# A change to a kernel

A Trainium2 kernel in raw Bass. Each change is traced through the code before it is run; then its result is given, and at the end why.

## The inputs

From the reference program:

~~~python
D_MODEL = 1024
BATCH = 1
SEQ = 256
DEPTH = 2
GRID_W = 64
CTX_LEN = 256
NORM_EPS = 1e-6
N_MOD = 6
HEAD_DIM = 64
N_Q_HEADS = 8
N_KV_HEADS = 2
GROUP = N_Q_HEADS // N_KV_HEADS
ATTN_W = N_Q_HEADS * HEAD_DIM
KV_W = N_KV_HEADS * HEAD_DIM
Q_BLOCK = 128
ROPE_THETA = 10000.0
HYENA_W = D_MODEL // 4
HYENA_SHORT = 3
HYENA_BANDS = 16
HYENA_EMB = 1 + 2 * HYENA_BANDS
HYENA_FFN = 64
HYENA_FAST_DECAY = 0.3
HYENA_SLOW_DECAY = 1.5
HYENA_TARGET = 1e-2
CONF_W = D_MODEL // 4
CONF_K = 31
N_BRANCH = 3
K_OFF = ATTN_W
HY_OFF = K_OFF + 2 * KV_W
CF_OFF = HY_OFF + 3 * HYENA_W
G_OFF = CF_OFF + 2 * CONF_W
IN_W = G_OFF + N_BRANCH * D_MODEL
N_EXPERTS = 16
N_GROUPS = 4
TOPK_GROUPS = 1
TOP_K = 2
EXPERT_FF = D_MODEL // 2
kernel_name = "hybrid_gated_attn_hyena_conformer_moe"
F32 = jnp.float32
~~~

The reference program's inputs, by name, type and shape:

~~~text
x: float32 [1, 256, 1024]
c: float32 [1, 1024]
ctx: float32 [1, 256, 1024]
c_ctx: float32 [1024]
w_mod: float32 [2, 1024, 6144]
b_mod: float32 [2, 6144]
g_norm1: float32 [2, 1024]
g_norm2: float32 [2, 1024]
w_in: float32 [2, 1024, 5120]
q_norm: float32 [2, 64]
k_norm: float32 [2, 64]
hy_short_w: float32 [2, 3, 768]
hy_short_b: float32 [2, 768]
hy_w1: float32 [2, 33, 64]
hy_b1: float32 [2, 64]
hy_w2: float32 [2, 64, 64]
hy_b2: float32 [2, 64]
hy_w3: float32 [2, 64, 512]
hy_freq: float32 [2, 64]
hy_bias: float32 [2, 256]
cf_dw_w: float32 [2, 31, 256]
cf_dw_b: float32 [2, 256]
cf_ln_g: float32 [2, 256]
cf_ln_b: float32 [2, 256]
p_attn: float32 [2, 512, 1024]
p_hyena: float32 [2, 256, 1024]
p_conv: float32 [2, 256, 1024]
w_out: float32 [2, 1024, 1024]
w_router: float32 [1024, 16]
b_router: float32 [16]
w_exp_gate: float32 [2, 16, 1024, 512]
w_exp_up: float32 [2, 16, 1024, 512]
w_exp_down: float32 [2, 16, 512, 1024]
~~~

## The kernel

This version passes the check below. Parts that the changes do not touch are left out, as marked.

~~~python
import math
from contextlib import ExitStack
import numpy as np
import concourse.bass as bass
from concourse import mybir
TABLES, TABLE_COLS = {}, 0
for _name, _n in (("ident", 128), ("ones", 128), ("headmean", 128), ("before", 128), ("iota", 128), ("rot", 128),
                  ("headsum", 2), ("fold", 2), ("first", 36), ("cosT", 256), ("sinT", 256)):
    TABLES[_name] = (TABLE_COLS, _n)
    TABLE_COLS += -(-_n // 8) * 8
def shape_constants(seq, hyena_w):
    f = np.float32
# ... lines 13 to 15 left out
    row, col = (t // 64)[:, None] * inv, (t % 64)[:, None] * inv
# ... lines 17 to 29 left out
    feat = np.concatenate([tl, np.cos(fr * w), -np.sin(fr * w)], axis=-1)
    lo, hi = math.log(1e-2) / 1.5, math.log(1e-2) / 0.3
    deltas = np.tile(np.linspace(lo, hi, hyena_w), 2)
    decay = np.exp(-tl * np.abs(deltas))
    tile2 = lambda a: np.ascontiguousarray(a.reshape(2, 128, -1).transpose(1, 0, 2)).reshape(128, -1)
# ... lines 35 to 46 left out
    for name, (c, n) in TABLES.items():
        packed[:, c:c + n] = tables[name]
    return {
# ... lines 50 to 56 stand in the diff
    L, D = a["w_mod"].shape[0], a["w_mod"].shape[1]
    def blocks(w, n):
        k, cols = w.shape[1] // P, w.shape[2]
        return w.reshape(L, k, P, cols // n, n).transpose(0, 3, 2, 1, 4).reshape(L, cols // n, P, k * n)
    def rows(w):
        return w.reshape(L, -1, P)
    def short(w):
        return np.concatenate([w, np.zeros_like(w)], axis=1)[:, None, :]
# ... lines 65 to 83 left out
def hybrid_backbone(nc, A, out):
    f32, f32r, i32 = mybir.dt.float32, mybir.dt.float32r, mybir.dt.int32
    ALU, ACT, AX = mybir.AluOpType, mybir.ActivationFunctionType, mybir.AxisListType
    MUL, ADD, SUB = ALU.mult, ALU.add, ALU.subtract
    P = 128
    KT, TOK = A["xT"].shape[1], A["xT"].shape[2]
    SEQ, D = TOK // 2, KT * P
    DEPTH, NE, FF = A["expert"].shape[0], A["expert"].shape[1], D // 2
# ... lines 92 to 94 left out
    RING = 3
    BIG = 1.0e30
    NI = NE + (2 * TOK - 1) // P
    TWO_PI_HI, TWO_PI_LO, ROUND = 6.28125, 2 * math.pi - 6.28125, 1.5 * 2.0 ** 23
    PI = 3.1415925
    LAYER_SEMS = (
        "hn", "mean_sq", "root",
        "H_ok", "U", "Y", "aT", "a_hi", "a_lo", "act_a", "affin", "cf_mean", "cf_n", "cf_o",
# ... lines 103 to 115 stand in the diff
    for j in range(8):
        units += [("in", j), ("mod", 16 + j)]
    FIRST_GATE = len(units)
# ... lines 119 to 123 left out
    at = {u: n for n, u in enumerate(units)}
    n_tiles = {"mod": 1, "in": 2, "gate": 2, "proj_h": 8, "proj_a": 4, "proj_c": 8, "out": 2}
    first_tile, total = [], 0
    for kind, _ in units:
# ... lines 128 to 130 left out
        kind, j = units[n]
        if kind in ("in", "gate"):
# ... lines 133 to 143 left out
    with ctx:
        base = [-(-nc.sbuf_base // 64) * 64]
        LIMIT = nc.sbuf_usable_end
        def at_byte(name, shape, dt, off):
            size = 4 * int(np.prod(shape[1:]))
            assert off + size <= LIMIT, (name, off + size - LIMIT)
            return nc.alloc_sbuf_tensor_at(name, shape, dt, offset=off)
# ... lines 151 to 163 left out
        ident, ones, headmean, before, iota, rot, headsum, fold, first, cosT, sinT = (
# ... lines 165 to 175 left out
        CONV = region(4)
        conv = at_byte("conv", [P, 2, TOK], f32, CONV)
        R1, R2, R3, R4 = region(16), region(16), region(16), region(16)
        R5, R6, R7, R8 = region(8), region(8), region(8), region(8)
        R9, RK, RV = region(12), region(4), region(2)
        K = 1024
        xT = at_byte("xT", [P, KT, TOK], f32, R7)
        h_hi, h_lo = at_byte("h_hi", [P, KT, TOK], f32r, R1), at_byte("h_lo", [P, KT, TOK], f32r, R2)
# ... lines 184 to 193 left out
        feat = at_byte("feat", [33, SEQ], f32, CONV)
# ... lines 195 to 200 left out
        decay = at_byte("decay", [P, 2, 512], f32, R4)
# ... lines 202 to 223 left out
        oh_hi, oh_lo = at_byte("oh_hi", [P, 2, TOK], f32r, R7), at_byte("oh_lo", [P, 2, TOK], f32r, R7 + 4 * K)
        gsig = at_byte("gsig", [P, 2, TOK], f32, R3 + 12 * K)
        probs = at_byte("probs", [P, 3, 512], f32, R9)
        pT = at_byte("pT", [P, 3, 512], f32, R9 + 6 * K)
        oa_hi, oa_lo = at_byte("oa_hi", [P, 4, TOK], f32r, R5), at_byte("oa_lo", [P, 4, TOK], f32r, R6)
        csq = at_byte("csq", [P, 2, TOK], f32, R9)
# ... lines 230 to 253 stand in the diff
        yrow = at_byte("yrow", [P, D], f32, R6 + 4 * K)
        HU, EW, EP = UE // 2, 12, 6
        stage_b = at_byte("stage_b", [P, 4 * HU], f32, R3)
# ... lines 257 to 264 left out
        mask_sums = at_byte("mask_sums", [P, 5 * NE], f32, R9 + 11 * K)
        lgT = at_byte("lgT", [NE, TOK], f32, R9 + 9 * K)
        comb = at_byte("comb", [P, 2, D], f32, R3 + 8 * K)
# ... lines 268 to 273 stand in the diff
        numbers = sorted(x.num for x in sems.values())
        assert numbers == list(range(numbers[0], numbers[0] + len(numbers)))
        def sem(l, name):
            if name in LAYER_SEMS:
                return sems[name]
            if (l, name) not in sems:
                sems[l, name] = ctx.enter_context(nc.semaphore(f"{name}_{l}"))
            return sems[l, name]
        class Program:
            def __init__(self, eng, name):
                self.eng, self.steps, self.count = eng, sem("all", name), 0
            def step(self, ins):
                self.count += 1
                ins.then_inc(self.steps, 1)
            def sync(self):
                self.eng.wait_ge(self.steps, self.count)
            def then(self, ins):
                self.step(ins)
                self.sync()
# ... lines 293 to 297 left out
        def filter_loads(eng, l):
            def load(l, name, dst, src):
                eng.dma_start(dst, src).then_inc(sem(l, name), 16)
# ... lines 301 to 306 left out
        def _(sp):
            def load(l, name, dst, src):
                sp.dma_start(dst, src).then_inc(sem(l, name), 16)
            for l in range(DEPTH):
                def unit(l, n):
                    if n >= RING:
                        sp.wait_ge(sem(l, "hi"), n - RING + 1)
                        sp.wait_ge(sem(l, "lo"), n - RING + 1)
                    sp.dma_start(stage[n % RING][:, :], unit_source(l, n)).then_inc(sem("all", f"w{n % RING}"), 16)
                T = span(l)
                S = lambda name, l=l: sem(l, name)
                if l > 0:
                    sp.wait_ge(sem("all", "layer_done"), l)
                    sp.sem_inc(sem("all", "passed"), 1)
                    filter_loads(sp, l)
                for n in range(NU):
                    if l == 0 or n >= RING:
                        unit(l, n)
                    if n == RING - 1:
                        load(l, "fil2_in", decay[:, :, :], A["c_decay"])
# ... lines 327 to 336 stand in the diff
                        load(l, "tab_in", fwd[:, :, :, :], A["c_fwd"])
                        load(l, "tab_in", inv[:, :, :, :], A["c_inv"])
                sp.wait_ge(sem(l, "lo"), NU)
                def expert_unit(e, i, j):
                    sp.wait_ge(S("e_lo"), i * EW + j + 1)
                    if j == 8:
                        sp.sem_inc(sem("all", "passed"), 1)
                    src = A["expert"][l, bass.ds(e, 1), j, :, :].rearrange("a p n -> p (a n)")
                    sp.dma_start(estage(j), src).then_inc(S(f"ew{j}"), 16)
# ... lines 346 to 354 stand in the diff
                for j in range(6):
                    expert_unit(0, 0, j)
# ... lines 357 to 369 stand in the diff
                    for n in range(RING):
                        unit(l + 1, n)
                sp.sem_inc(sem("all", "engine_done"), 1)
                sp.wait_ge(sem("all", "layer_done"), l + 1)
            sp.wait_ge(sem("all", "rows_out"), 2 * 16)
        @block.gpsimd
        def _(pool):
            def load(l, name, dst, src):
                pool.dma_start(dst, src).then_inc(sem(l, name), 16)
            for l in range(DEPTH):
                T = span(l)
                S = lambda name, l=l: sem(l, name)
                if l > 0:
                    pool.wait_ge(sem("all", "layer_done"), l)
                    pool.sem_inc(sem("all", "passed"), 1)
                HALF = KT * TOK // 2
                pool.wait_ge(S("zr"), first_tile[at["gate", 0]])
                pool.wait_ge(S("spill"), 16)
                load(l, "x_back", xT[:, 0:KT // 2, :], x_spill[:, 0:HALF])
                for t in range(KT):
                    pool.wait_ge(S("m_hi"), t + 1)
                    nc.gpsimd.tensor_tensor(m_lo[:, t, 0:T], merged[:, t, 0:T], m_hi[:, t, 0:T].bitcast(f32), SUB).then_inc(S("m_lo"), 1)
                pool.wait_ge(S("zr"), first_tile[at["out", 0]])
# ... lines 393 to 399 stand in the diff
                        pool.indirect_dma_start(
                            out=yg[:, t, c, :], out_offset=None, in_=y_rows,
                            in_offset=bass.IndirectOffsetOnAxis(ap=rowid[:, 2 * t + c:2 * t + c + 1], axis=0),
                        ).then_inc(S(f"yg{t // 2}"), 16)
                pool.sem_inc(sem("all", "engine_done"), 1)
        @block.scalar
        def _(act):
            a = Program(act, "act_steps")
            def fn(out_, in_, f, **kw):
                return nc.scalar.activation(out_, in_, f, **kw)
            def load(l, name, dst, src):
                act.dma_start(dst, src).then_inc(sem(l, name), 16)
            for l in range(DEPTH):
# ... lines 413 to 417 left out
                def split(n):
                    act.wait_ge(sem("all", f"w{n % RING}"), 16 * (l * len(range(n % RING, NU, RING)) + n // RING + 1))
                    if n >= RING:
                        act.wait_ge(S("zr"), first_tile[n - RING + 1])
                    fn(whi[n % RING][:, :], stage[n % RING][:, :], ACT.Copy).then_inc(S("hi"), 1)
# ... lines 423 to 426 left out
                if l > 0:
                    act.wait_ge(sem("all", "layer_done"), l)
                    act.sem_inc(sem("all", "passed"), 1)
# ... lines 430 to 436 left out
                    act.wait_ge(sem("all", "c_in"), 32)
                    fn(ccol_s[:, :], ccol[:, :], ACT.Silu).then_inc(sem("all", "c_silu"), 1)
                    act.wait_ge(sem("all", "c_silu"), 1)
                    act.wait_ge(sem("all", "cst_zero"), 1)
                    fn(cst[:, :, 0:2], ccol_s[:, :].rearrange("p (s k) -> p k s", s=2), ACT.Copy).then_inc(sem("all", "c_hi"), 1)
# ... lines 442 to 450 left out
                for n, (kind, j) in enumerate(units):
# ... lines 452 to 468 left out
                                act.wait_ge(sem("all", "x_in"), 16)
# ... lines 470 to 556 left out
                    if 1 <= i <= NH and NS == 2:
                        act.wait_ge(S("pT"), NF * i)
                        fn(pT[:, 2, :], bank[5][:, :], ACT.Copy).then_inc(S("pT_act"), 1)
                    if 0 <= i < NH:
                        act.wait_ge(S("nmax"), i + 1)
                        if i >= 1:
                            act.wait_ge(S("pT"), NF * i)
# ... lines 564 to 569 left out
                    if 1 <= i <= NH:
                        if i % 2 == 0:
                            act.wait_ge(S("pv"), i)
                            fn(oa_hi[:, i // 2 - 1, 0:T], bank[7][:, 0:T], ACT.Copy).then_inc(S("oa_hi"), 1)
# ... lines 574 to 580 left out
                    if n == at["gate", 10]:
                        for t in range(2):
# ... lines 583 to 586 left out
                            fn(oc_hi[:, t, 0:T], co[:, t, 0:T], ACT.Copy).then_inc(S("oc_hi"), 1)
                    if kind == "proj_c":
                        for t in range(KT):
                            act.wait_ge(S("mg_c"), t + 1)
                            fn(m_hi[:, t, 0:T], merged[:, t, 0:T], ACT.Copy).then_inc(S("m_hi"), 1)
                squares(KT - 2, KT)
                act.wait_ge(S("mean_sq"), 5)
                fn(rs[:, 0:T], rs[:, 0:T], ACT.Sqrt).then_inc(S("root"), 1)
                act.wait_ge(S("zr"), total)
# ... lines 596 to 620 stand in the diff
                    fn(half_unit(whi, j % EP), estage(j), ACT.Copy).then_inc(S("e_hi"), 1)
                def gathered(i):
                    act.wait_ge(S("e_used"), i * EW - 4 + EP)
# ... lines 624 to 632 stand in the diff
                    for c in range(2):
                        ins = fn(yrow[:, c * 512:(c + 1) * 512], bank[6 + c][:, :], ACT.Copy)
                    ins.then_inc(S("e_yev"), 1)
                def item(i, more):
# ... lines 637 to 640 left out
                    fn(act_s[:, :], bank[0][:, :], ACT.Silu).then_inc(S("silu"), 1)
                    esplit(i, 10)
                    esplit(i, 11)
                    if more:
                        esplit(i + 1, 0)
                        gathered(i + 1)
# ... lines 647 to 662 stand in the diff
                y_evac(last + 1)
                act.sem_inc(sem("all", "engine_done"), 1)
                if l == DEPTH - 1:
                    for t in range(2):
                        act.wait_ge(S("x_moe"), (t + 1) * KT)
                        act.dma_start(out[:, :, t * P:(t + 1) * P], xT[:, :, t * P:(t + 1) * P]).then_inc(sem("all", "rows_out"), 16)
                    act.wait_ge(sem("all", "rows_out"), 32)
        @block.vector
        def _(dve):
            v = Program(dve, "dve_steps")
            V = nc.vector
            def tt(o, x, y, op):
                return V.tensor_tensor(o, x, y, op)
            def ts(o, x, s1, s2, op0, op1=None):
                return V.tensor_scalar(o, x, s1, s2, op0, op1) if op1 is not None else V.tensor_scalar(o, x, s1, None, op0)
# ... lines 678 to 684 stand in the diff
                T = span(l)
                NS = seqs(l)
# ... lines 687 to 690 left out
                def split(n):
                    dve.wait_ge(S("hi"), n + 1)
                    if n >= RING:
                        dve.wait_ge(S("zr"), first_tile[n - RING + 1])
                    tt(wlo[n % RING][:, :], stage[n % RING][:, :], whi[n % RING][:, :].bitcast(f32), SUB).then_inc(S("lo"), 1)
# ... lines 696 to 714 left out
                def inverse_rms(name, T_, bnk):
                    dve.wait_ge(S(f"{name}_stat"), KT)
                    ts(rs[:, 0:T_], bnk[:, 0:T_], 1.0 / D, EPS, MUL, ADD).then_inc(S("mean_sq"), 1)
# ... lines 718 to 720 left out
                    dve.wait_ge(sem("all", "layer_done"), l)
                    dve.sem_inc(sem("all", "passed"), 1)
                dve.sem_inc(S("glu_free"), 1)
                if l == 0:
                    dve.wait_ge(sem("all", "c_hi"), 1)
                    tt(cst[:, :, 2:4], ccol_s[:, :].rearrange("p (s k) -> p k s", s=2), cst[:, :, 0:2].bitcast(f32), SUB).then_inc(sem("all", "c_lo"), 1)
# ... lines 727 to 750 left out
                for n, (kind, j) in enumerate(units):
# ... lines 752 to 779 left out
                    if n == at["mod", 19]:
                        dve.wait_ge(S("f_mm"), 6)
                        v.step(V.tensor_copy(H[:, 0, :, :].rearrange("p f n -> p (f n)"), bank[3][:, :]))
                        V.tensor_copy(H[:, 1, :, :].rearrange("p f n -> p (f n)"), bank[4][:, :]).then_inc(S("H_ok"), 1)
                    if 1 <= n - H_SLOT <= KT:
                        k = n - H_SLOT
                        dve.wait_ge(S("h_hi"), k)
                        tt(h_lo[:, k - 1, :], hm[:, (k - 1) % 2, :], h_hi[:, k - 1, :].bitcast(f32), SUB).then_inc(S("h_lo"), 1)
                    if kind == "in" and j < 2:
                        for t in range(2):
                            i = 2 * j + t
                            dve.wait_ge(S(f"zf{(m + t) % 2}"), (m + t) // 2 + 1)
                            if i == 0:
                                dve.wait_ge(S("h_lo"), KT)
                            ts(q[:, i, 0:T], zraw[:, i, 0:T], vcol(94), None, MUL).then_inc(S("q_g"), 1)
                    if n == Q_SLOT:
                        dve.wait_ge(S("q_stat"), 1)
                        NQ = NT * NH
                        fl = rsq[:, :, :].rearrange("p t h -> p (t h)")
                        ts(fl[:, 0:NQ], bank[5][:, 0:NQ], 1.0, 64.0 * EPS, MUL, ADD).then_inc(S("mean_sq"), 1)
                    if n == Q_SLOT + 1:
                        dve.wait_ge(S("root"), 2)
                        v.then(V.reciprocal(fl[:, 0:NQ], fl[:, 0:NQ]))
                        for i in range(4):
                            dve.wait_ge(S("q_rot"), 4)
                            dve.wait_ge(S("q_g"), i + 1)
                            v.then(tt(ropet[:, i % 2, :], bank[2 + i // 2][:, (i % 2) * SEQ:(i % 2 + 1) * SEQ], sinT[:, :], MUL))
                            v.then(tt(q[:, i, 0:SEQ], q[:, i, 0:SEQ], cosT[:, :], MUL))
                            tt(q[:, i, 0:SEQ], q[:, i, 0:SEQ], ropet[:, i % 2, :], ADD).then_inc(S("q_ok"), 1)
                    if n == K_SLOT:
                        dve.wait_ge(S("k_stat"), 1)
                        ts(krs[:, :], bank[4][:, :], EPS, None, ADD).then_inc(S("mean_sq"), 1)
                    if n == K_SLOT + 1:
# ... lines 813 to 815 left out
                        ts(kraw[:, :], kraw[:, :], vcol(95), None, MUL).then_inc(S("k_g"), 1)
                    if n == KROT_SLOT + 1:
                        dve.wait_ge(S("k_rot"), 1)
# ... lines 819 to 826 stand in the diff
                                if (g, h) != (1, 1):
                                    v.step(ins)
                        ins.then_inc(S("k_ok"), 1)
                    if kind == "in" and 3 <= j < 6:
                        for t in range(2):
# ... lines 832 to 837 left out
                            stt(dst[:, :, 0:SEQ - 1], src[:, :, 1:SEQ], vcol(64 + 12 + i), dst[:, :, 0:SEQ - 1], MUL, ADD).then_inc(S("short"), 1)
                        if j == 5:
                            for t in range(2):
                                dve.wait_ge(S("short"), 5 + t)
                                tt(zhy[:, 2 + t, 0:T], zhy[:, 4 + t, 0:T], zhy[:, 2 + t, 0:T], MUL).then_inc(S("u"), 1)
                    if n == U_SLOT:
                        dve.wait_ge(S("uT"), 2)
                        V.tensor_copy(urow[:, 1, 0:T], bank[6][:, 0:T]).then_inc(S("u_dve"), 1)
# ... lines 846 to 896 left out
                        V.tensor_copy(pT[:, 1, :], bank[6][:, :]).then_inc(S("pT_dve"), 1)
# ... lines 898 to 910 left out
                    if 1 <= i <= NH and i % 2 == 0:
                        dve.wait_ge(S("oa_hi"), i // 2)
                        tt(oa_lo[:, i // 2 - 1, 0:T], bank[7][:, 0:T], oa_hi[:, i // 2 - 1, 0:T].bitcast(f32), SUB).then_inc(S("oa_lo"), 1)
                    if at["in", 7] <= n < at["gate", 8] and n + 1 != at["proj_h", 0] and taps_done < 31:
                        more = 2 if n < FIRST_GATE else 4
                        taps(taps_done, taps_done + more)
                        taps_done = min(31, taps_done + more)
                        if taps_done == 31:
                            dve.sem_inc(S("conv_ok"), 1)
                    if n == at["gate", 8]:
                        dve.wait_ge(S("cf_mean"), 1)
                        for t in range(2):
                            stt(conv[:, t, 0:T], bank[5][:, 0:T], -1.0 / 256, conv[:, t, 0:T], MUL, ADD).then_inc(S("cf_xc"), 1)
                    if n == at["gate", 9]:
                        dve.wait_ge(S("cf_var"), 1)
                        ts(crs[:, 0:T], bank[6][:, 0:T], 1.0 / 256, EPS, MUL, ADD).then_inc(S("mean_sq"), 1)
# ... lines 927 to 930 left out
                    if n == at["gate", 10]:
                        for t in range(2):
                            dve.wait_ge(S("oc_hi"), t + 1)
                            tt(oc_lo[:, t, 0:T], co[:, t, 0:T], oc_hi[:, t, 0:T].bitcast(f32), SUB).then_inc(S("oc_lo"), 1)
# ... lines 935 to 946 left out
                dve.sem_inc(S("e_lo"), EW)
                def esplit(i, j):
# ... lines 949 to 965 stand in the diff
                aff = rt[:, 0, 0:W]
                e3 = lambda x: x.rearrange("p (t e) -> p t e", e=NE)
                row = lambda i: rt[:, i, 0:W]
# ... lines 969 to 1007 left out
                ins.then_inc(S("routed"), 1)
                for c in range(2):
                    v.then(tt(row(6), aff, row(3 + c), MUL))
                    v.then(V.reduce_sum(tokv[:, 1 + c, 0:NT], e3(row(6)), AX.X))
                v.then(tt(tokv[:, 3, 0:NT], tokv[:, 1, 0:NT], tokv[:, 2, 0:NT], ADD))
# ... lines 1013 to 1020 stand in the diff
                for c in range(2, TOK // P):
                    v.then(stt(chunks[:, :], counts, float(c * P), chunks[:, :], ALU.is_gt, ADD))
                v.then(V.memset(ends[:, :, :], 0.0))
# ... lines 1024 to 1031 left out
                v.then(V.reduce_sum(item_f[:, :], before_end[:, :, :], AX.X))
                v.then(V.tensor_copy(items_i[0:1, 0:NI], item_f[0:1, :]))
                ts(items_i[0:1, NI:NI + 1], end[0:1, NE - 1:NE], -1.0, None, ADD).then_inc(S("items_ok"), 1)
# ... lines 1035 to 1069 stand in the diff
                    dve.wait_ge(S("e_used"), i * EW + 8 + EP)
                    tt(act_a[:, :], act_s[:, :], bank[1][:, :], MUL).then_inc(S("act_a"), 1)
                    if more:
                        esplit(i + 1, 0)
                    dve.wait_ge(S("a_hi"), i + 1)
                    tt(a_lo[:, :, :].rearrange("p k n -> p (k n)"), bank[0][:, :], a_hi[:, :, :].rearrange("p k n -> p (k n)").bitcast(f32), SUB).then_inc(S("a_lo"), 1)
# ... lines 1076 to 1097 stand in the diff
                dve.wait_ge(S("y_out"), (last + 3) * 16)
                dve.sem_inc(S("rows_ok"), 1)
                for t in range(NT + 1):
                    if t < NT:
# ... lines 1102 to 1105 left out
                        stt(comb[:, t % 2, :], yg[:, t, 1, :], tokv[:, 2, t:t + 1], comb[:, t % 2, :], MUL, ADD).then_inc(S("combined"), 1)
                    if t >= 1:
                        u = t - 1
                        dve.wait_ge(S("combT"), u + 1)
                        for k in range(KT):
                            b = 2 * (u % 2) + k // 4
                            c_ = slice(u * P, (u + 1) * P)
                            stt(xT[:, k, c_], bank[b][:, (k % 4) * P:(k % 4 + 1) * P], shift(5, k, u // 2), xT[:, k, c_], MUL, ADD).then_inc(S("x_moe"), 1)
                dve.wait_ge(S("x_moe"), NT * KT)
                dve.sem_inc(S("moe_x"), 1)
                if l < DEPTH - 1:
                    dve.wait_ge(sem("all", "engine_done"), 4 * (l + 1))
                    dve.sem_clear(range(numbers[0], numbers[-1] + 1)).then_inc(sem("all", "layer_done"), 1)
                else:
                    dve.sem_inc(sem("all", "layer_done"), 1)
        @block.tensor
        def _(pe):
            MM = nc.tensor.matmul
            def T_(o, i, n=P):
                return nc.tensor.transpose(o, i, ident[0:n, 0:n])
            pe.wait_ge(sem("all", "const_in"), 2 * 16)
            for l in range(DEPTH):
# ... lines 1128 to 1134 left out
                    pe.wait_ge(sem("all", "layer_done"), l)
                    pe.sem_inc(sem("all", "passed"), 1)
# ... lines 1137 to 1145 left out
                def mod_columns(jj):
# ... lines 1147 to 1150 left out
                    for c in range(2):
                        col = (2 * jj + c) * 2
# ... lines 1153 to 1159 left out
                for n, (kind, j) in enumerate(units):
                    m = first_tile[n]
                    unit_ready(n)
                    hi, lo = unit_view(whi[n % RING], n), unit_view(wlo[n % RING], n)
# ... lines 1164 to 1166 left out
                            pe.wait_ge(sem("all", "c_lo"), 1)
# ... lines 1168 to 1304 left out
                    if 0 <= i < NH:
# ... lines 1306 to 1318 left out
                        ins.then_inc(S("score"), 1)
                    if 1 <= i <= NH:
                        if NS == 2:
                            pe.wait_ge(S("pT_act"), NS * (i - 1) + 1)
# ... lines 1323 to 1325 left out
                            ins.then_inc(S("pT"), 1)
# ... lines 1327 to 1334 left out
                        pe.wait_ge(S("pT_act"), NS * (i - 1) + 1)
                        pe.wait_ge(S("pT_dve"), i)
                        for kt in range(4):
                            ins = MM(o[:, 0:SEQ], vv(kt), pT[:, kt // 2, (kt % 2) * 256:(kt % 2 + 1) * 256], start=(kt == 0), stop=(kt == 3))
                        if NS == 2:
                            pe.wait_ge(S("pT_act"), NS * i)
                            for kt in range(2):
                                ins = MM(o[:, SEQ:TOK], vv(2 + kt), pT[:, 2, kt * 256:(kt + 1) * 256], start=(kt == 0), stop=(kt == 1))
                        ins.then_inc(S("pv"), 1)
# ... lines 1344 to 1348 left out
                    if n == at["gate", 9]:
                        pe.wait_ge(S("cf_sq"), 2)
                        for t in range(2):
                            ins = MM(bank[6][:, 0:T], ones[:, :], csq[:, t, 0:T], start=(t == 0), stop=(t == 1))
# ... lines 1353 to 1359 stand in the diff
                    ins = MM(bank[7][0:NE, 0:T], wr[:, k, :], h2T[:, k, 0:T], start=(k == 0), stop=(k == KT - 1))
                    if k < 4:
                        for t in range(NT):
                            row = T_(row_bank(t)[:, k * P:(k + 1) * P], h2T[:, k, t * P:(t + 1) * P])
                            if k == 3:
                                row.then_inc(S("rows"), 1)
# ... lines 1366 to 1372 stand in the diff
                    if t == 0:
                        pe.wait_ge(S("lgT"), 1)
                        for tt_ in range(NT):
                            ins = T_(bank[7][:, tt_ * NE:(tt_ + 1) * NE], lgT[:, tt_ * P:(tt_ + 1) * P], NE)
                        ins.then_inc(S("logits"), 1)
                pe.wait_ge(S("routed"), 1)
                MM(bank[7][:, 0:NT * NE], before[:, :], rt[:, 5, 0:NT * NE], start=True, stop=False)
# ... lines 1380 to 1403 stand in the diff
                    for j in range(8):
                        pe.wait_ge(S("e_lo"), i * EW + j + 1 + EW)
                        hi = half_unit(whi, j % EP).rearrange("p (k n) -> p k n", k=2)
                        lo = half_unit(wlo, j % EP).rearrange("p (k n) -> p k n", k=2)
                        for k in range(2):
                            kk = 2 * (j % 4) + k
                            o = bank[j // 4][:, :]
                            MM(o, xg_hi[:, kk, :], hi[:, k, :], start=(kk == 0), stop=False)
                            MM(o, xg_hi[:, kk, :], lo[:, k, :], start=False, stop=False)
                            ins = MM(o, xg_lo[:, kk, :], hi[:, k, :], start=False, stop=(kk == KT - 1))
# ... lines 1414 to 1430 stand in the diff
                    for j in range(8, EW):
                        pe.wait_ge(S("e_lo"), i * EW + j + 1 + EW)
                        hi, lo = half_unit(whi, j % EP), half_unit(wlo, j % EP)
                        kk = j - 8
                        for c in range(2):
                            o = bank[6 + c][:, :]
                            cc = slice(c * 512, (c + 1) * 512)
                            MM(o, a_hi[:, kk, :], hi[:, cc], start=(kk == 0), stop=False)
# ... lines 1439 to 1448 stand in the diff
                for t in range(NT):
                    pe.wait_ge(S("combined"), t + 1)
                    if t >= 2:
                        pe.wait_ge(S("x_moe"), (t - 1) * KT)
# ... lines 1453 to 1456 left out
                pe.sem_inc(sem("all", "engine_done"), 1)
# ... lines 1458 to 1480 left out
~~~

## The check

Each version is built for the chip and then run in the instruction-level simulator with its race detector on. The run must end, and the outputs must be finite and agree with the reference within bounds. A version can fail by a data race, a semaphore race, a deadlock, NaN or inf, wrong values, a read of memory that it has not written, or a refusal by the build. The simulator fills memory that was never written with NaN and refuses most reads of bytes that still belong to an earlier tile.

## Change 1, to the kernel above

~~~diff
--- before.py
+++ after.py
@@ -50,7 +50,7 @@
         "c_tables": packed,
         "c_fwd": np.concatenate([tile2(cc), tile2(ss)], axis=1),
         "c_inv": np.concatenate([tile2(cc.T / seq), tile2(ss.T / seq)], axis=1),
-        "c_feat": feat.T, "c_decay": tile2(decay),
+        "c_feat": feat.T, "c_decay": tile2(decay), "c_zero": np.zeros((128, 4 * hyena_w)),
     }, f
 def weight_layouts(a):
     P = 128
@@ -103,13 +103,13 @@
         "cf_sq", "cf_var", "cf_xc", "combT", "lg", "lgT", "combined", "conv_ok", "e_hi", "e_lo",
         "e_used", "e_yev", "ew0", "ew1", "ew2", "ew3", "ew4", "ew5", "ew6", "ew7", "ew8", "ew9", "ew10", "ew11",
         "exp", "f_abs", "f_arg", "f_mm", "f_raw", "f_sd", "f_sin",
-        "g_cols", "g_rows", "glu_free", "glu_ok", "h2", "h_hi", "h_lo", "hi",
+        "g_cols", "glu_free", "glu_ok", "h2", "h_hi", "h_lo", "hi",
         "hm", "hy_o", "k_g", "k_ok", "k_rot", "k_sq", "k_stat", "lo", "logits", "m_hi",
         "m_lo", "mg_a", "mg_c", "mg_h", "mod_done", "modcol", "moe_x", "n1_sq", "n1_stat", "n2_sq", "n2_stat", "nmax", "oa_hi", "oa_lo", "oc_hi", "oc_lo",
-        "oh_hi", "oh_lo", "pT", "pT_act", "pT_dve", "pick", "places", "probs", "pv", "q_g", "q_ok", "q_rot", "q_sq", "q_stat", "items_ok", "routed",
-        "row_hi", "row_lo", "rows", "rows_ok", "score", "short", "silu", "tab_in", "u", "uT",
+        "oh_hi", "oh_lo", "pT", "pT_act", "pT_dve", "places", "probs", "pv", "q_g", "q_ok", "q_rot", "q_sq", "q_stat", "items_ok", "routed",
+        "row_a", "row_d", "rows", "rows_ok", "rowid_ok", "xload", "score", "short", "silu", "tab_in", "u", "uT",
         "u_act", "u_dve", "v_ok", "vrows",
-        "x_moe", "xg_hi", "xg_lo", "xr_a", "xr_d", "y_hy", "y_out", "zf0", "zf1",
+        "x_moe", "xg_hi", "xg_lo", "y_hy", "y_out", "zf0", "zf1",
         "zr", "fil_in", "fil2_in", "spill",
     )
     units = [("mod", j) for j in range(16)]
@@ -230,24 +230,20 @@
         crs = at_byte("crs", [P, TOK], f32, R9 + 4 * K)
         co = at_byte("co", [P, 2, TOK], f32, R9 + 6 * K)
         oc_hi, oc_lo = at_byte("oc_hi", [P, 2, TOK], f32r, R8), at_byte("oc_lo", [P, 2, TOK], f32r, R8 + 4 * K)
-        t_hi, t_lo = at_byte("t_hi", [P, 4, D], f32r, R1), at_byte("t_lo", [P, 4, D], f32r, R2)
+        trow = at_byte("trow", [P, 4, D], f32, R1)
         h2T = at_byte("h2T", [P, KT, TOK], f32, R3)
         wr = at_byte("wr", [P, KT, NE], f32, R9)
         rt = at_byte("rt", [P, 14, 64], f32, R9 + 512)
         grp = at_byte("grp", [P, 8, 16], f32, R9 + 512 + 3584)
-        posm = at_byte("posm", [P, 4, NI + 1], f32, R9 + 5 * K)
         tokv = at_byte("tokv", [P, 6, 4], f32, R9 + 5 * K + 512)
         rowid = at_byte("rowid", [P, 8], i32, R9 + 6 * K)
         chunks, starts = at_byte("chunks", [P, NE], f32, R9 + 6 * K + 64), at_byte("starts", [P, NE], f32, R9 + 6 * K + 128)
         ends = at_byte("ends", [P, 2, 8 + NE], f32, R9 + 6 * K + 192)
-        item_base = at_byte("item_base", [P, NI + 1], f32, R9 + 6 * K + 384)
         item_f = at_byte("item_f", [P, NI], f32, R9 + 6 * K + 512)
         items_i = at_byte("items_i", [1, NI + 1], i32, R9 + 6 * K + 640)
         before_end = at_byte("before_end", [P, NI, NE], f32, R9 + 7 * K)
         xpick = at_byte("xpick", [P, D], f32, RK)
-        zero_rows = at_byte("zero_rows", [P, D], f32, RK)
         xg_hi, xg_lo = at_byte("xg_hi", [P, KT, P], f32r, R4), at_byte("xg_lo", [P, KT, P], f32r, R4 + 4 * K)
-        pick = at_byte("pick", [P, 4, P], f32r, R4 + 8 * K)
         act_s = at_byte("act_s", [P, FF], f32, R4 + 10 * K)
         act_a = at_byte("act_a", [P, FF], f32, R4 + 12 * K)
         a_hi, a_lo = at_byte("a_hi", [P, 4, P], f32r, R5), at_byte("a_lo", [P, 4, P], f32r, R5 + 2 * K)
@@ -268,6 +264,7 @@
         bank = [ctx.enter_context(nc.psum_tensor(f"bank{i}", [P, 512], f32)) for i in range(8)]
         x_spill = nc.dram_tensor("x_spill", (P, KT * TOK), f32, kind="Internal").ap()
         y_rows = nc.dram_tensor("y_rows", ((NI + 1) * P, D), f32, kind="Internal").ap()
+        x_rows = nc.dram_tensor("x_rows", ((NI + 1) * P, D), f32, kind="Internal").ap()
         def row_bank(b):
             return bank[b % 7]
         sems = {name: ctx.enter_context(nc.semaphore(name)) for name in LAYER_SEMS}
@@ -327,10 +324,11 @@
                         load(l, "fil2_in", fwd0[:, :, :, :], A["c_fwd"])
                     if n == 6:
                         load(l, "spill", x_spill, xT[:, :, :].rearrange("p k n -> p (k n)"))
-                    if l == 0 and n == at["in", 1]:
-                        sp.wait_ge(sem("all", "zeros"), 1)
-                        for b in range(NE + 1, NI + 1):
-                            load("all", "y_zeroed", y_rows[b * P:(b + 1) * P, :], zero_rows[:, :])
+                    if l == 0 and at["in", 1] <= n < at["in", 1] + NI:
+                        b = n - at["in", 1] + 1
+                        load("all", "rows_zeroed", x_rows[b * P:(b + 1) * P, :], A["c_zero"])
+                        if b > NE:
+                            load("all", "rows_zeroed", y_rows[b * P:(b + 1) * P, :], A["c_zero"])
                     if n == at["in", 3]:
                         sp.wait_ge(sem(l, "spill"), 16)
                         sp.wait_ge(sem(l, "h_lo"), KT)
@@ -346,9 +344,17 @@
                 def y_out(i):
                     sp.wait_ge(S("e_yev"), i + 1)
                     sp.dma_start(y_rows[bass.ds(i * P, P), :], yrow[:, :]).then_inc(S("y_out"), 16)
-                def second_half(e, i):
+                def load_rows(i):
+                    if isinstance(i, int) and i == 0:
+                        sp.wait_ge(S("scattered"), 2 * (T // P) * 16)
+                    else:
+                        sp.wait_ge(S("g_cols"), i * 2)
+                    sp.dma_start(xpick[:, :], x_rows[bass.ds((i + 1) * P, P), :]).then_inc(S("xload"), 16)
+                def second_half(e, i, more):
                     for j in range(6, 10):
                         expert_unit(e, i, j)
+                    if more:
+                        load_rows(i + 1)
                     y_out(i)
                     for j in range(10, EW):
                         expert_unit(e, i, j)
@@ -357,13 +363,14 @@
                 sp.wait_ge(S("rows"), 2 * (T // P))
                 sp.wait_ge(S("items_ok"), 1)
                 last = sp.value_load(items_i[0:1, NI:NI + 1], min_val=NE - 1, max_val=NI - 1)
+                load_rows(0)
                 with sp.Fori(0, last) as i:
                     e = sp.value_load(items_i[0:1, bass.ds(i, 1)], min_val=0, max_val=NE - 1)
                     e_next = sp.value_load(items_i[0:1, bass.ds(i + 1, 1)], min_val=0, max_val=NE - 1)
-                    second_half(e, i)
+                    second_half(e, i, True)
                     for j in range(6):
                         expert_unit(e_next, i + 1, j)
-                second_half(NE - 1, last)
+                second_half(NE - 1, last, False)
                 y_out(last + 1)
                 if l < DEPTH - 1:
                     sp.wait_ge(S("e_lo"), last * EW + 2 * EW)
@@ -393,7 +400,16 @@
                 load(l, "x_back2", xT[:, KT // 2:, :], x_spill[:, HALF:])
                 load(l, "x_back2", wr[:, :, :], A["router"])
                 if l == 0:
-                    pool.wait_ge(sem("all", "y_zeroed"), (NI - NE) * 16)
+                    pool.wait_ge(sem("all", "rows_zeroed"), (2 * NI - NE) * 16)
+                pool.wait_ge(S("rowid_ok"), 1)
+                pool.wait_ge(S("row_a"), T // P)
+                pool.wait_ge(S("row_d"), T // P)
+                for t in range(T // P):
+                    for c in range(2):
+                        pool.indirect_dma_start(
+                            out=x_rows, out_offset=bass.IndirectOffsetOnAxis(ap=rowid[:, 2 * t + c:2 * t + c + 1], axis=0),
+                            in_=trow[:, t, :], in_offset=None,
+                        ).then_inc(S("scattered"), 16)
                 pool.wait_ge(S("rows_ok"), 1)
                 for t in range(T // P):
                     for c in range(2):
@@ -596,25 +612,25 @@
                 act.sem_inc(S("e_hi"), EW)
                 act.sem_inc(S("y_out"), 16)
                 NT = T // P
-                def rows_high(b):
+                def rows_out_(b):
                     t, c = b % NT, b // NT
                     act.wait_ge(S("rows"), b + 1)
-                    fn(t_hi[:, t, c * 512:(c + 1) * 512], row_bank(b)[:, :], ACT.Copy).then_inc(S("row_hi"), 1)
+                    fn(trow[:, t, c * 512:(c + 1) * 512], row_bank(b)[:, :], ACT.Copy).then_inc(S("row_a"), 1)
                 for k in range(KT):
                     act.wait_ge(S("hn"), KT + k + 1)
                     for s in range(NS):
                         c = slice(s * SEQ, (s + 1) * SEQ)
                         fn(h2T[:, k, c], hn[:, k % 2, c], ACT.Identity, scale=amp[:, 1, k, s:s + 1],
                            bias=modT[:, 48 + 2 * k + s:49 + 2 * k + s]).then_inc(S("h2"), 1)
-                    if 4 <= k < 4 + NT:
-                        rows_high(k - 4)
+                    if 4 <= k < 4 + NT and k % 2 == 0:
+                        rows_out_(k - 4)
                 act.wait_ge(S("lg"), 1)
                 fn(lgT[:, 0:T], bank[7][0:NE, 0:T], ACT.Copy).then_inc(S("lgT"), 1)
-                rows_high(NT)
+                rows_out_(NT)
                 act.wait_ge(S("logits"), 1)
                 fn(rt[:, 0, 0:NT * NE], bank[7][:, 0:NT * NE], ACT.Sigmoid).then_inc(S("affin"), 1)
-                for b in range(NT + 1, 2 * NT):
-                    rows_high(b)
+                for b in range(NT + 2, 2 * NT, 2):
+                    rows_out_(b)
                 def esplit(i, j):
                     act.wait_ge(S(f"ew{j}"), (i + 1) * 16)
                     act.wait_ge(S("e_used"), i * EW + j + 1)
@@ -624,9 +640,6 @@
                     for c in range(2):
                         act.wait_ge(S("g_cols"), i * 2 + c + 1)
                         fn(xg_hi[:, 4 * c:4 * c + 4, :].rearrange("p k n -> p (k n)"), bank[4 + c][:, :], ACT.Copy).then_inc(S("xg_hi"), 1)
-                def picked(i):
-                    act.wait_ge(S("g_rows"), i * 2 + 3)
-                    fn(xpick[:, 0:512], bank[2][:, :], ACT.Copy).then_inc(S("xr_a"), 1)
                 def y_evac(i):
                     act.wait_ge(S("y_out"), i * 16 + 16)
                     act.wait_ge(S("e_used"), i * EW + EP)
@@ -647,16 +660,13 @@
                     act.wait_ge(S("aT"), i + 1)
                     fn(a_hi[:, :, :].rearrange("p k n -> p (k n)"), bank[0][:, :], ACT.Copy).then_inc(S("a_hi"), 1)
                     if more:
-                        picked(i + 2)
                         for j in range(1, 6):
                             esplit(i + 1, j)
                 for j in range(6):
                     esplit(0, j)
                 act.wait_ge(S("items_ok"), 1)
                 last = act.value_load(items_i[0:1, NI:NI + 1], min_val=NE - 1, max_val=NI - 1)
-                picked(0)
                 gathered(0)
-                picked(1)
                 with act.Fori(0, last) as i:
                     item(i, True)
                 item(last, False)
@@ -678,7 +688,6 @@
             def stt(o, x, s, y, op0, op1):
                 return V.scalar_tensor_tensor(out=o, in0=x, scalar=s, in1=y, op0=op0, op1=op1)
             V.memset(cst[:, :, :].bitcast(f32), 0.0).then_inc(sem("all", "cst_zero"), 1)
-            V.memset(zero_rows[:, :], 0.0).then_inc(sem("all", "zeros"), 1)
             v.then(V.memset(glu[:, :, :, :], 0.0))
             dve.wait_ge(sem("all", "const_in"), 2 * 16)
             for l in range(DEPTH):
@@ -819,8 +828,6 @@
                         v.then(tt(ropet[:, 0, :], bank[4][:, 0:SEQ], sinT[:, :], MUL))
                         v.then(tt(kraw[:, 0:SEQ], kraw[:, 0:SEQ], cosT[:, :], MUL))
                         v.then(tt(kraw[:, 0:SEQ], kraw[:, 0:SEQ], ropet[:, 0, :], ADD))
-                        if l == 0:
-                            dve.wait_ge(sem("all", "y_zeroed"), (NI - NE) * 16)
                         for g in range(2):
                             for h in range(2):
                                 ins = V.tensor_copy(kd[64 * h:64 * h + 64, g, :], kraw[64 * g:64 * g + 64, :])
@@ -949,17 +956,17 @@
                     dve.wait_ge(S("e_hi"), i * EW + j + 1 + EW)
                     dve.wait_ge(S("e_used"), i * EW + j + 1)
                     tt(half_unit(wlo, j % EP), estage(j), half_unit(whi, j % EP).bitcast(f32), SUB).then_inc(S("e_lo"), 1)
-                def rows_low(b):
+                def rows_out_(b):
                     t, c = b % NT, b // NT
-                    dve.wait_ge(S("row_hi"), b + 1)
-                    tt(t_lo[:, t, c * 512:(c + 1) * 512], row_bank(b)[:, :], t_hi[:, t, c * 512:(c + 1) * 512].bitcast(f32), SUB).then_inc(S("row_lo"), 1)
+                    dve.wait_ge(S("rows"), b + 1)
+                    V.tensor_copy(trow[:, t, c * 512:(c + 1) * 512], row_bank(b)[:, :]).then_inc(S("row_d"), 1)
                 inverse_rms("n2", T, bank[2])
                 for k in range(KT):
                     if k >= 2:
                         dve.wait_ge(S("h2"), NS * (k - 1))
                     tt(hn[:, k % 2, 0:T], xT[:, k, 0:T], rs[:, 0:T], MUL).then_inc(S("hn"), 1)
-                for b in range(NT):
-                    rows_low(b)
+                for b in range(1, NT, 2):
+                    rows_out_(b)
                 W = NT * NE
                 dve.wait_ge(sem("all", "c_in"), 32)
                 dve.wait_ge(S("affin"), 1)
@@ -1013,8 +1020,8 @@
                 v.then(V.reciprocal(tokv[:, 3, 0:NT], tokv[:, 3, 0:NT]))
                 for c in range(2):
                     v.then(tt(tokv[:, 1 + c, 0:NT], tokv[:, 1 + c, 0:NT], tokv[:, 3, 0:NT], MUL))
-                for b in range(NT, 2 * NT):
-                    rows_low(b)
+                for b in range(NT + 1, 2 * NT, 2):
+                    rows_out_(b)
                 dve.wait_ge(S("places"), 1)
                 counts = bank[7][:, 64:64 + NE]
                 v.then(ts(chunks[:, :], counts, float(P), 1.0, ALU.is_gt, ADD))
@@ -1035,35 +1042,21 @@
                 st = starts[:, :].unsqueeze(1).to_broadcast([P, NT, NE])
                 v.then(ts(e3(row(6)), st, float(P), None, MUL))
                 v.then(tt(row(7), row(6), bank[7][:, 0:W], ADD))
-                v.step(V.memset(posm[:, :, :], 0.0))
-                v.then(ts(item_base[:, :], iota[:, 0:NI + 1], float(P), -1.0, MUL, ADD))
-                ib = item_base[:, :].unsqueeze(1).to_broadcast([P, NT, NI + 1])
-                rel = rt[:, 8:10, :].rearrange("p a n -> p (a n)")[:, 0:NT * (NI + 1)].rearrange("p (t i) -> p t i", t=NT)
                 for c in range(2):
                     v.then(tt(row(6), row(7), row(3 + c), MUL))
                     v.then(V.reduce_sum(tokv[:, 4 + c, 0:NT], e3(row(6)), AX.X))
-                    v.then(tt(rel, tokv[:, 4 + c, 0:NT].unsqueeze(2).to_broadcast([P, NT, NI + 1]), ib, SUB))
-                    v.then(stt(rel, rel, float(P), rel, ALU.is_le, MUL))
-                    v.then(stt(posm[:, 0:NT, :], rel, 0.0, posm[:, 0:NT, :], ALU.max, ADD))
-                    v.then(ts(rowid[:, c:c + 2 * NT - 1:2], tokv[:, 4 + c, 0:NT], float(P), None, ADD))
-                v.then(ts(posm[:, :, :], posm[:, :, :], -1.0, None, ADD))
-                def picks(i, col):
-                    dve.wait_ge(S("g_rows"), i * 2 + 2)
-                    for t in range(NT):
-                        ins = ts(pick[:, t, :], iota[:, :], posm[:, t, col], None, ALU.is_equal)
-                    ins.then_inc(S("pick"), 1)
+                    ins = ts(rowid[:, c:c + 2 * NT - 1:2], tokv[:, 4 + c, 0:NT], float(P), None, ADD)
+                    if c == 0:
+                        v.then(ins)
+                    else:
+                        ins.then_inc(S("rowid_ok"), 1)
                 def gathered(i, c):
                     dve.wait_ge(S("xg_hi"), i * 2 + c + 1)
                     dst = xg_lo[:, 4 * c:4 * c + 4, :].rearrange("p k n -> p (k n)")
                     hi = xg_hi[:, 4 * c:4 * c + 4, :].rearrange("p k n -> p (k n)").bitcast(f32)
                     tt(dst, bank[4 + c][:, :], hi, SUB).then_inc(S("xg_lo"), 1)
-                def picked(i):
-                    dve.wait_ge(S("g_rows"), i * 2 + 4)
-                    V.tensor_copy(xpick[:, 512:1024], bank[3][:, :]).then_inc(S("xr_d"), 1)
                 def item(i, more):
                     esplit(i, 6)
-                    if more:
-                        picks(i + 2, bass.ds(i + 2, 1))
                     for j in range(7, EW):
                         esplit(i, j)
                     dve.wait_ge(S("silu"), i + 1)
@@ -1076,22 +1069,14 @@
                     if more:
                         gathered(i + 1, 0)
                         gathered(i + 1, 1)
-                        esplit(i + 1, 1)
-                        picked(i + 2)
-                        for j in range(2, 6):
+                        for j in range(1, 6):
                             esplit(i + 1, j)
                 dve.wait_ge(S("items_ok"), 1)
                 last = dve.value_load(items_i[0:1, NI:NI + 1], min_val=NE - 1, max_val=NI - 1)
-                picks(0, slice(0, 1))
-                for j in range(2):
+                for j in range(6):
                     esplit(0, j)
-                picked(0)
-                picks(1, slice(1, 2))
                 gathered(0, 0)
                 gathered(0, 1)
-                picked(1)
-                for j in range(2, 6):
-                    esplit(0, j)
                 with dve.Fori(0, last) as i:
                     item(i, True)
                 item(last, False)
@@ -1353,7 +1338,6 @@
                         ins.then_inc(S("cf_var"), 1)
                 square_sums(KT - 2, KT)
                 pe.sem_inc(S("e_used"), EP)
-                pe.sem_inc(S("g_rows"), 2)
                 pe.wait_ge(S("x_back2"), 32)
                 for k in range(KT):
                     pe.wait_ge(S("h2"), NS * (k + 1))
@@ -1366,7 +1350,7 @@
                 ins.then_inc(S("lg"), 1)
                 for t in range(NT):
                     if NT + t >= 7:
-                        pe.wait_ge(S("row_lo"), 1)
+                        pe.wait_ge(S("row_a"), 1)
                     for k in range(4):
                         row = T_(row_bank(NT + t)[:, k * P:(k + 1) * P], h2T[:, 4 + k, t * P:(t + 1) * P])
                     row.then_inc(S("rows"), 1)
@@ -1380,24 +1364,15 @@
                 MM(bank[7][:, 0:NT * NE], ones[:, :], mask_sums[:, 0:NT * NE], start=False, stop=True)
                 ins = MM(bank[7][:, 64:64 + NE], ones[:, :], mask_sums[:, NT * NE:(NT + 1) * NE], start=True, stop=True)
                 ins.then_inc(S("places"), 1)
-                pe.wait_ge(S("row_lo"), 2 * NT)
+                pe.wait_ge(S("row_a"), NT)
+                pe.wait_ge(S("row_d"), NT)
                 pe.wait_ge(S("items_ok"), 1)
                 last = pe.value_load(items_i[0:1, NI:NI + 1], min_val=NE - 1, max_val=NI - 1)
-                def pick_rows(i, q0, q1):
-                    for q_ in range(q0, q1):
-                        c, t, part = q_ // (2 * NT), q_ // 2 % NT, q_ % 2
-                        if q_ == 0:
-                            pe.wait_ge(S("pick"), i + 1)
-                        ins = MM(bank[2 + c][:, :], pick[:, t, :], (t_hi, t_lo)[part][:, t, c * 512:(c + 1) * 512],
-                                 start=(t + part == 0), stop=(t == NT - 1 and part == 1))
-                        if t == NT - 1 and part == 1:
-                            ins.then_inc(S("g_rows"), 1)
                 def pick_columns(i, c):
-                    pe.wait_ge(S(("xr_a", "xr_d")[c]), i + 1)
+                    pe.wait_ge(S("xload"), (i + 1) * 16)
                     for k in range(4):
                         ins = T_(bank[4 + c][:, k * P:(k + 1) * P], xpick[:, (4 * c + k) * P:(4 * c + k + 1) * P])
                     ins.then_inc(S("g_cols"), 1)
-                GSTEPS = (0, 0, 0, 0, 2, 4, 6, 8, 12) if NT == 4 else (0, 0, 0, 0, 0, 0, 0, 1, 4)
                 def item(i, more):
                     pe.wait_ge(S("xg_hi"), i * 2 + 2)
                     pe.wait_ge(S("xg_lo"), i * 2 + 2)
@@ -1414,17 +1389,10 @@
                         ins.then_inc(S("e_used"), 1)
                         if more and j < 2:
                             pick_columns(i + 1, j)
-                        if more and j == 3:
-                            pe.wait_ge(S("xr_a"), i + 2)
-                            pe.wait_ge(S("xr_d"), i + 2)
-                        if more:
-                            pick_rows(i + 2, GSTEPS[j], GSTEPS[j + 1])
                     pe.wait_ge(S("act_a"), i + 1)
                     for k in range(4):
                         ins = T_(bank[0][:, k * P:(k + 1) * P], act_a[:, k * P:(k + 1) * P])
                     ins.then_inc(S("aT"), 1)
-                    if more:
-                        pick_rows(i + 2, GSTEPS[8], 4 * NT)
                     pe.wait_ge(S("a_hi"), i + 1)
                     pe.wait_ge(S("a_lo"), i + 1)
                     pe.wait_ge(S("e_yev"), i + 1)
@@ -1439,10 +1407,8 @@
                             MM(o, a_hi[:, kk, :], lo[:, cc], start=False, stop=False)
                             ins = MM(o, a_lo[:, kk, :], hi[:, cc], start=False, stop=(kk == 3))
                         ins.then_inc(S("e_used"), 1)
-                pick_rows(0, 0, 4 * NT)
                 pick_columns(0, 0)
                 pick_columns(0, 1)
-                pick_rows(1, 0, 4 * NT)
                 with pe.Fori(0, last) as i:
                     item(i, True)
                 item(last, False)
~~~

### Trace

1. The hunks, in order.
- Adds input `c_zero`, 128 × 4·hyena_w = 1024 zeros.
- `LAYER_SEMS` loses `g_rows`, `pick`, `row_hi`, `row_lo`, `xr_a`, `xr_d` and gains `row_a`, `row_d`, `rowid_ok`, `xload`. `scattered` is not in the list.
- `trow` [P,4,D] f32 in R1 replaces `t_hi`/`t_lo`; `posm`, `item_base`, `zero_rows`, `pick` go.
- New DRAM tensor `x_rows`, (NI+1)·128 rows.
- SP zeroes `x_rows` and `y_rows` blocks on `rows_zeroed`; new `load_rows` into `xpick` on `xload`.
- Pool waits for `rows_zeroed`, `rowid_ok`, `row_a`, `row_d`, then scatters `trow` on `scattered`.
- ACT copies even row banks to `trow`; `picked` goes.
- DVE loses the `zeros` memset and the `y_zeroed` wait, copies odd row banks, and increments `rowid_ok`; `picks`, `picked` go.
- PE loses the `g_rows` seed and `pick_rows`; `pick_columns` waits on `xload`.

2. Numbers. TOK = 512, NE = 16, NI = 16 + 1023//128 = 23. The branches on `NT == 4` and `NS == 2` suggest NT = 4 in layer 0 and NT = 2 in layer 1; `span` is left out.

3. Does the zeroing count match? b runs 1..23 on `x_rows` (23 DMAs) and 17..23 on `y_rows` (7). The total 30·16 equals `(2 * NI - NE) * 16` = 480. The loop needs `at["in", 1] + 23 <= NU`. After `in 1` come 14 units before `FIRST_GATE`, then gates up to at least 10, so 23 units exist. `rowid` = place + P, so block 0 is never read. Pool's wait puts the zeroing before the scatter. The dropped DVE wait protected `kd` against the DMA read of `zero_rows` in RK, a read that is gone.

4. `scattered` across layers. `sem(l, name)` creates `scattered_0` and `scattered_1`, so no clear is needed. The wait is 2·NT·16: 128 in layer 0 and 64 in layer 1, the full count of Pool's DMAs. Six layer semaphores go and four come; two per-layer ones are added and `zeros` goes, so the total does not grow.

5. Who writes `trow`? With NT = 4, ACT copies b = 0, 2 (k = 4, 6), then 4, then `range(6, 8, 2)` = 6: four increments. DVE copies 1, 3, 5, 7: four. With NT = 2, ACT copies 0 and 2, DVE 1 and 3. All (t, c) pairs are covered, and Pool's waits for `row_a` and `row_d` at NT are the final counts. `trow` takes the bytes `t_hi` had. DVE's write into R1 formerly followed ACT's through `row_hi`; it now follows `rows`, a PE completion that comes after the PE's reads of `h_hi`.

6. Row-bank reuse. `row_bank(7)` is bank 0; PE waits `row_a >= 1`, which is ACT's copy of b = 0, now the only reader of that block. Each row block b has one reader. `inverse_rms` reads bank 2 before `hn`, `h2` and the transposes. PE waits both counts before the expert loop writes banks 0, 1, 4, 5, 6. No bank is shared in time.

7. The scatter. `rowid` for c = 0 ends in `v.then`; c = 1 carries `rowid_ok`, and both precede it on DVE. The Trainium skill, DMA: Bandwidth & Descriptors, asks for unique indices within one indirect scatter; place = start·128 + rank is distinct per token and expert. The eight scatters share the declared destination `out=x_rows` with nothing between them, but their rows are disjoint. How the detector sizes an indirect write is not stated; this stays a possible report.

8. Does anything overwrite `trow` during the scatter? `estage` and `stage_b` are partly left out; `stage_b` starts at R3 and R1 held `t_hi` throughout the expert loop, which shows R1 live there. The next layer writes R1 after `layer_done`, which follows `engine_done` from SP, which waited for `scattered`.

9. Deadlock? `load_rows(0)` blocks SP until the scatter ends, after `expert_unit(0, 0, 0..5)` was issued. DVE produces `row_d` and `rowid_ok` before its `esplit`. ACT's `row_a` precedes its `esplit`. In trip i SP waits `g_cols >= 2i+2` in `load_rows(i + 1)`; PE has made both increments before `item(i)` or in `item(i-1)` at j = 0, 1. PE at item i, j = 0 waits `xload >= (i+2)·16`. SP first issues units 6..9 of item i, needing `e_lo >= 12i + 10`; with the seed of 12 this is a split of item i−1. No cycle.

10. `xpick` write after read. `load_rows(i+1)` waits `g_cols >= 2(i+1)`, both transposing groups of item i: i = 0 needs 2, i = 5 needs 12. Closed. Only one `xload` DMA is in flight at a time, since the next waits on `g_cols`, which follows PE's wait on the previous one. In the loop `i` is a register, so `isinstance` selects the `g_cols` branch. The largest block is last+1 ≤ 23, in bounds. The first load overwrites `kd` in RK after `scattered` ← `row_a` ← `rows`, later than attention on PE.

11. Waits removed with `pick_rows`: `pick`, `xr_a`, `xr_d`. Did they guard banks 4 and 5? `pick_columns(i+1)` overwrites them after `item(i)` waits `xg_hi` and `xg_lo >= 2i+2`, the reads of item i. `pick_columns(0, ·)` follows the `row_a`/`row_d` waits. ACT's `gathered` begins with `e_used >= i·EW − 4 + EP`, which is 2 for i = 0, met by the seed of 6.

12. `xg_hi` in R4 for item 0: it follows `g_cols`, a PE completion later than all earlier PE work. `rowid` is reread by the gathers and not rewritten within the layer.

13. Clear of `xload`, `rowid_ok`, `row_a`, `row_d`. DVE clears after `engine_done >= 4`. The last load is `load_rows(last)` in trip last−1, giving (last+1)·16, which PE waits for in `pick_columns(last, ·)`. Pool waits on the other three before its `engine_done`. Every increment is observed before the clear.

14. Layer 1. Scatters overwrite rows that layer 0 loaded; `layer_done` orders them. Unfilled rows keep layer 0's finite values in place of zeros; they yield `y_rows` rows that `rowid` never gathers, and a matmul output row depends only on its own token. `xpick` still holds exact f32 rows, so values are unchanged.

15. Legality. The zeroing is a DRAM-to-DRAM copy on SP, [128,1024] on both sides, provided `f` casts `c_zero` from float64; those lines are left out. The scatter is on GpSimd with an SBUF source and an int32 index. Copies from PSUM to f32 SBUF are ordinary.

16. Weighing. No certain fault appears in the printed lines. The riskiest new access is the reload of `xpick`, closed by `sp.wait_ge(S("g_cols"), i * 2)` and `pe.wait_ge(S("xload"), (i + 1) * 16)`. Possible faults, in order: a race report on the unordered scatters, then a build refusal on the new input or the register-indexed load. The forecast is a pass.

Verdict before the run: it passes the check (chance of passing: 70 in 100).

### Result

The version passed the check. It also gave the right result on a Trainium2 chip.

## Why change 1 passed

A near version failed with a semaphore race:

~~~text
SemaphoreRace: Pool (I-10469) drains, which waits for semaphore $198 scattered to reach 192, the software DGE's count for the DMAs it queued on it, but the semaphore is at 64 after being decremented or cleared without a dma_reset: on hardware Pool is still waiting (dma_reset the semaphore before clearing it).
~~~

From that version to this one:

~~~diff
--- before.py
+++ after.py
@@ -108,5 +108,5 @@
         "m_lo", "mg_a", "mg_c", "mg_h", "mod_done", "modcol", "moe_x", "n1_sq", "n1_stat", "n2_sq", "n2_stat", "nmax", "oa_hi", "oa_lo", "oc_hi", "oc_lo",
         "oh_hi", "oh_lo", "pT", "pT_act", "pT_dve", "places", "probs", "pv", "q_g", "q_ok", "q_rot", "q_sq", "q_stat", "items_ok", "routed",
-        "row_a", "row_d", "rows", "rows_ok", "rowid_ok", "scattered", "xload", "score", "short", "silu", "tab_in", "u", "uT",
+        "row_a", "row_d", "rows", "rows_ok", "rowid_ok", "xload", "score", "short", "silu", "tab_in", "u", "uT",
         "u_act", "u_dve", "v_ok", "vrows",
         "x_moe", "xg_hi", "xg_lo", "y_hy", "y_out", "zf0", "zf1",
~~~

The new scatter is issued from Pool and counts on `S("scattered")`. `sem(l, name)` returns one shared semaphore for a name in `LAYER_SEMS` and a fresh per-layer one otherwise. DVE clears the shared ones between layers with `dve.sem_clear(range(numbers[0], numbers[-1] + 1))`.

In the near version `"scattered"` stood in the list. Layer 0's eight scatters brought it to 128, the clear reset it, and layer 1's four brought it to 64. The message has Pool draining for 192 = 128 + 64, with the semaphore at 64. The NT values of 4 and 2 are inferred from these numbers, as `span` is left out.

The rule comes from the message: the software DGE keeps its own count of the DMAs queued on a semaphore, so a clear without `dma_reset` leaves Pool waiting. No chip run of that version is shown.

Here the name is out of the list, so each layer has its own semaphore, never cleared, and `sp.wait_ge(S("scattered"), 2 * (T // P) * 16)` meets the full count. Pool's older semaphores `x_back`, `x_back2` and `yg…` are absent from the printed lines of the list, likely for the same reason. `xload` is cleared, but SP issues its DMAs.

The trace in hindsight. Step 4 decided it: `scattered` is per layer, with waits of 128 and 64 that match the message's 192. It said only "no clear is needed" and missed that a clear of this Pool-DMA semaphore is itself the fault.

Two details of the trace are false, and neither changes the outcome. Step 3 counts 14 units after `in 1` before `FIRST_GATE`; the printed loop gives 13 (`mod 17`, then `in` and `mod` for j = 2 to 7), and with `in 1` itself and gates 0 to 10 the 23 units still exist. Step 5 says that DVE's write into R1 formerly followed ACT's through `row_hi`; the old DVE code wrote `t_lo` in R2 and only read `t_hi` in R1, so its write into R1 is new.

The result settles step 7's doubt about a race report on the unordered scatters, and steps 15 and 16's doubts about `c_zero` and the register-indexed load. Step 2 guessed NT, since `span` is left out; the message's 64 and 192 agree with it. Steps 3 (`NU`), 8 (`estage`) and 15 (the cast) rested on left-out lines.

To carry over. When a change adds a DMA issued from GpSimd to a kernel that clears a range of semaphores between layers, check whether its completion semaphore falls in the cleared range; it must stay outside it, or get a `dma_reset` before the clear.
